# A change to a kernel

A Trainium2 kernel in raw Bass. Each change is traced through the code before it is run; then its result is given, and at the end why.

## The inputs

From the reference program:

~~~python
D_MODEL = 1024
BATCH = 1
SEQ = 256
DEPTH = 2
POOL_WINDOWS = (2, 4, 8, 16)
N_POOL_GROUPS = len(POOL_WINDOWS)
POOL_WIDTH = D_MODEL // 2
POOL_GROUP = POOL_WIDTH // N_POOL_GROUPS
RET_HEADS = 4
RET_QK_DIM = 64
RET_V_DIM = 128
RET_WIDTH = RET_HEADS * RET_V_DIM
RET_CHUNK = 128
ROPE_BASE = 10000.0
AB_SPLITS = (POOL_WIDTH,
             POOL_WIDTH + RET_HEADS * RET_QK_DIM,
             POOL_WIDTH + 2 * RET_HEADS * RET_QK_DIM,
             POOL_WIDTH + 2 * RET_HEADS * RET_QK_DIM + RET_WIDTH)
AB_IN = POOL_WIDTH + 2 * RET_HEADS * RET_QK_DIM + 2 * RET_WIDTH
AB_OUT_IN = POOL_WIDTH + RET_WIDTH
HGRN_HEADS = 8
HGRN_EXPAND = 128
HGRN_FDIM = HGRN_HEADS * HGRN_EXPAND
HGRN_V_DIM = D_MODEL // HGRN_HEADS
HGRN_CHUNK = 32
C_SPLITS = (HGRN_FDIM, 2 * HGRN_FDIM, 2 * HGRN_FDIM + D_MODEL)
C_IN = 2 * HGRN_FDIM + 2 * D_MODEL
PEER_HEADS = 8
PEER_NKEYS = 128
PEER_EXPERTS = PEER_NKEYS * PEER_NKEYS
PEER_KEY_DIM = 256
PEER_HALF = PEER_KEY_DIM // 2
def setup_inputs(seed=0):
    out = dict(first_inputs(seed))
    for name, value in second_inputs(seed + 1).items():
        if name != "x":
            out[name + "_2"] = value
    return out
def setup_inputs(seed=0):
    import zlib
    import numpy as np
    out = dict(_drawn_inputs(seed))
    spreads = {}
    factors = {'pool_scale': 3.306, 'ret_norm_g': 3.698, 'hgrn_norm_g': 4.118}
    for name, (base, spread) in spreads.items():
        noise = np.random.default_rng([zlib.crc32(name.encode()), seed]).standard_normal(out[name].shape)
        drawn = base * np.exp(spread * noise) if base else spread * noise
        out[name] = jnp.asarray(drawn.astype(out[name].dtype))
    for name, factor in factors.items():
        out[name] = (out[name] * factor).astype(out[name].dtype)
    return out
~~~

## The kernel

This version passes the check below. Parts that the changes do not touch are left out, as marked.

~~~python
from contextlib import ExitStack
import numpy as np
import concourse.bass as bass
from concourse import mybir
F32 = mybir.dt.float32
F32R = mybir.dt.float32r
BF16 = mybir.dt.bfloat16
U32 = mybir.dt.uint32
ALU = mybir.AluOpType
ACT = mybir.ActivationFunctionType
AX = mybir.AxisListType.X
P = 128
D = 1024
DC = D // P
T = 256
# ... lines 16 to 18 left out
SLOTS = 3
NEG = -3.0e38
HEADS = 8
HP = 2 * HEADS
KEYS = 128
TOPK = 16
EARLY = 80
EXP_AT = 72
SELS = HEADS * TOPK
UNROLL = 2 * SLOTS
PARTS = 3
GB = 4
BATCHES = T // GB
PER_TURN = 4
TURNS = BATCHES // PER_TURN
VREST = KEYS - SLOTS * TURNS
assert EARLY + SLOTS * TURNS == KEYS and VREST % SLOTS == 2
# ... lines 36 to 45 left out
STREAM = [("ab_in", 16, "col"), ("ab_out", 8, "row"),
          ("wq0", HP, "col"), ("u0", KEYS, "col"), ("v0", KEYS, "row"),
          ("c_in", 32, "col"), ("c_out", 8, "row"),
          ("wq1", HP, "col"), ("u1", KEYS, "col"), ("v1", KEYS, "row"),
          ("s_in", 44, "col"), ("s_out", 16, "row"),
          ("wq2", HP, "col"), ("u2", KEYS, "col"), ("v2", KEYS, "row")]
# ... lines 52 to 54 left out
class Slab:
    def __init__(self, base, turn=None):
        self.base, self.turn = base, turn
    def __add__(self, n):
        return Slab(self.base + n, self.turn)
    def __sub__(self, n):
        return Slab(self.base - n, self.turn)
    @property
    def slot(self):
        return self.base % SLOTS
    def index(self, less=0):
        n = self.base - less
        return n if self.turn is None else self.turn * SLOTS + n
    def round(self, times=1, more=0):
        n = (self.base // SLOTS) * times + more
        return n if self.turn is None else self.turn * times + n
class Steps:
    def __init__(self, eng, sem):
        self.eng, self.sem, self.n = eng, sem, 0
    def do(self, ins):
        ins.then_inc(self.sem, 1)
        self.n += 1
    def join(self):
        self.eng.wait_ge(self.sem, self.n)
class Kernel:
    def __init__(self, nc, ctx, dram, out, stages):
        self.nc, self.d, self.out = nc, dram, out
        self.stages = stages
        self.first, self.kind, self.cols_before = {}, [], [0]
        self.count = {}
        for name, n, kind in STREAM:
# ... lines 86 to 89 left out
            for _ in range(n):
                self.kind.append(kind)
                self.cols_before.append(self.cols_before[-1] + (kind == "col"))
        self.total = len(self.kind)
        def sb(name, shape, dt=F32):
            return ctx.enter_context(nc.sbuf_tensor(name, shape, dt))
        def ps(name, shape):
            return ctx.enter_context(nc.psum_tensor(name, shape, F32))
        self.sem_names = []
        def sem(name):
            self.sem_names.append(name)
            return ctx.enter_context(nc.semaphore(name))
        self.ring = [sb(f"ring{i}", [P, D]) for i in range(SLOTS)]
        self.w_hi = [sb(f"w_hi{i}", [P, D], F32R) for i in range(SLOTS)]
        self.w_lo = [sb(f"w_lo{i}", [P, D], F32R) for i in range(SLOTS)]
        self.x_hi = sb("x_hi", [P, DC, TM], F32R)
        self.x_lo = sb("x_lo", [P, DC, TM], F32R)
        self.h = sb("h_tok", [P, NT, D])
        self.big = sb("work", [P, KEYS * T])
        self.c_hi = [sb(f"c_hi{i}", [P, T], F32R) for i in range(SLOTS)]
        self.c_lo = [sb(f"c_lo{i}", [P, T], F32R) for i in range(SLOTS)]
        self.oh1_room = sb("onehot_i1", [P, 2, GB, P])
        self.oh2_room = sb("gated_onehot_i2", [P, 2, GB, P])
        room = self.oh1_room[:, :, :, :].rearrange("p j t i -> p (j t i)")
        self.oh1 = room[:, 0:GB * P].bitcast(BF16).rearrange("p (j t i) -> p j t i", j=2, t=GB)
        self.gate = room[:, GB * P:GB * P + PARTS * T // 2].bitcast(BF16).rearrange("p (n t) -> p n t", n=PARTS)
# ... lines 116 to 124 stand in the diff
        self.small = sb("small", [P, 128])
        self.col = [ps(f"col{i}", [P, 512]) for i in range(SLOTS)]
        self.misc = ps("misc", [P, 512])
        self.acc = [ps(f"acc{i}", [P, 512]) for i in range(4)]
        self.load = [sem(f"slab_loaded{i}") for i in range(SLOTS)]
        self.hi = [sem(f"hi_ready{i}") for i in range(SLOTS)]
        self.lo = [sem(f"lo_ready{i}") for i in range(SLOTS)]
        self.used = sem("slab_used")
        self.evac = sem("column_evacuated")
# ... lines 134 to 136 left out
        self.dve_step = sem("dve_step")
# ... lines 138 to 144 left out
        self.norms = self.norms_before(None)
        self.var = sem("variance_ready")
        self.sq = sem("squares_ready")
        self.std = sem("std_ready")
        self.stored = sem("output_stored")
        self.keys = sem("keys_loaded")
        self.s_full = sem("scores_full")
        self.s_evac = sem("scores_evacuated")
        self.m_ready = sem("gate_max_subtracted")
# ... lines 154 to 160 stand in the diff
        self.coef_h = sem("coef_hi_ready")
        self.mload = [sem(f"mixer_const{i}_loaded") for i in range(3)]
        self.m = {name: sem(name) for name in (
            "pool_ready", "pool_mixed", "rope_ready", "ret_scores", "ret_probs", "ret_out", "ret_y", "ret_yT",
            "y_ready",
            "c_lb", "c_lbe", "c_f", "c_logf", "c_b", "c_exps", "c_diff", "c_expdiff", "c_kout", "c_koutT", "c_ktok", "c_qk", "c_scores", "c_probs",
            "c_state_psum", "c_state", "c_out", "c_msq", "c_y", "c_yT",
            "s_conv", "s_silu", "s_xsT", "s_xtok", "s_dt", "s_dtb", "s_exps", "s_w", "s_ln", "s_a", "s_cs", "s_diff", "s_exp2", "s_xdt", "s_btokT", "s_btok", "s_cb", "s_cbm",
            "s_st", "s_state", "s_yoff", "s_yoffd", "s_am", "s_seg", "s_E", "s_P", "s_ydiag", "s_ysum", "s_gated", "s_msq", "s_y", "s_yT")}
    def cols(self, s):
        n = self.cols_before[s.base]
        return n if s.turn is None else s.turn * SLOTS + n
    def after_s(self, name):
        return "s" in self.stages and self.stages.index("s") < self.stages.index(name)
    def rows_in_slot(self, s, more=0):
        n = sum(self.kind[m] == "row" for m in range(s.slot, s.base, SLOTS)) + more
        return n if s.turn is None else s.turn + n
    def rows(self, s, more=0):
        n = s.base - self.cols_before[s.base] + more
        return n if s.turn is None else s.turn * SLOTS + n
    def norms_before(self, stage):
        n = 0
        for name in self.stages:
            if name == stage:
                return n
            n += 2 if name == "s" else 1
        return n
# ... lines 188 to 193 stand in the diff
    def next(self, sem, n=1):
        self.skip(sem, n)
        self.eng.wait_ge(sem, self.seen[sem.name])
    def skip(self, sem, n):
        self.seen[sem.name] = self.seen.get(sem.name, 0) + n
    def count(self, sem):
        return self.seen.get(sem.name, 0)
G_AT = (0, 2 * D, 4 * D)
# ... lines 202 to 204 left out
QT = EARLY * T
SCORES = QT + HP * T
KEYT = SCORES + NT * HP * KEYS
# ... lines 208 to 210 left out
assert KEYT + HP * KEYS <= KEYS * T
def view(t, at, *shape, p=P):
    n = int(np.prod(shape))
    v = t[0:p, at:at + n]
    if len(shape) == 1:
        return v
    names = "abcd"[:len(shape)]
    sizes = dict(zip(names[1:], shape[1:], strict=True))
    return v.rearrange(f"p ({' '.join(names)}) -> p {' '.join(names)}", **sizes)
class Lay:
    def __init__(self, k, at, end=KEYS * T):
        self.k, self.at, self.end = k, at, end
    def __call__(self, *shape, p=P):
        v = view(self.k.big, self.at, *shape, p=p)
        self.at += int(np.prod(shape))
        assert self.at <= self.end, (self.at, self.end)
        return v
def slab_view(k, s):
    return (k.w_hi[s.slot][:, :].rearrange("p (c n) -> p c n", c=DC),
            k.w_lo[s.slot][:, :].rearrange("p (c n) -> p c n", c=DC))
def sync_program(k, sp):
# ... lines 232 to 236 left out
    def put(name, s, n):
        if s.turn is not None or s.base >= SLOTS:
            sp.wait_ge(k.lo[s.slot], s.round())
        src = k.d[name][:, n, :] if name[0] == "v" else k.d[name][n, :, :]
        sp.dma_start(k.ring[s.slot][:, :], src).then_inc(k.load[s.slot], 16)
    def stream(name):
        first, count = k.first[name], k.count[name]
# ... lines 244 to 247 left out
        with sp.Fori(0, rounds) as i:
# ... lines 249 to 252 left out
    def row(name, dst, i, sem):
        src = k.d[name][i:i + 1, :]
        sp.dma_start(dst, src.to_broadcast([P, src.shape[1]])).then_inc(sem, 16)
    def norm_param(slot, gain, bias=None):
        row(gain[0], view(k.big, G_AT[slot], D), gain[1], k.param[slot])
        if bias:
            row(bias[0], view(k.big, G_AT[slot] + D, D), bias[1], k.param[slot])
    def load(dst, name, i):
        sp.dma_start(dst, k.d[name]).then_inc(k.mload[i], 16)
    def keys(layer):
        if k.norms_before(f"peer{layer}"):
            sp.wait_ge(k.h_ready, k.norms_before(f"peer{layer}"))
        sp.dma_start(view(k.big, KEYT, HP, KEYS), k.d["keys"][layer]).then_inc(k.keys, 16)
    def peer(layer):
        stream(f"wq{layer}")
        keys(layer)
        stream(f"u{layer}")
        stream(f"v{layer}")
        last = Slab(k.first[f"v{layer}"] + KEYS - 1)
        sp.wait_ge(k.coef[last.slot], k.rows_in_slot(last, 1))
# ... lines 273 to 315 left out
def split_rest(k, eng, s):
    eng.wait_ge(k.hi[s.slot], s.round(1, 1))
    eng.tensor_tensor(k.w_lo[s.slot][:, :], k.ring[s.slot][:, :], k.w_hi[s.slot][:, :].bitcast(F32),
                      ALU.subtract).then_inc(k.lo[s.slot], 1)
def gpsimd_program(k, pool):
    def run(name, at, rounds):
        with pool.Fori(0, rounds) as i:
            for p in range(SLOTS):
                split_rest(k, pool, Slab(k.first[name] + at + p, i))
    def run_third(name, at, rounds):
        with pool.Fori(0, rounds) as i:
# ... lines 327 to 333 left out
    def peer(layer):
        stage(f"wq{layer}", HP)
        u, v = f"u{layer}", f"v{layer}"
        stage(u, KEYS)
        run(v, 0, TURNS)
        some(v, KEYS - VREST, KEYS - VREST + 2)
        run_third(v, KEYS - VREST + 2, VREST // SLOTS)
# ... lines 341 to 346 left out
class Tensor:
    def __init__(self, k, pe):
        self.k, self.pe, self.w = k, pe, Waits(pe)
    def split_matmuls(self, out, a, b, start, stop, **kw):
        pe = self.pe
        pe.matmul(out, a[0], b[0], start=start, stop=False, **kw)
        pe.matmul(out, a[0], b[1], start=False, stop=False, **kw)
        return pe.matmul(out, a[1], b[0], start=False, stop=stop, **kw)
    def slab_ready(self, s):
        self.pe.wait_ge(self.k.lo[s.slot], s.round(1, 1))
# ... lines 357 to 360 left out
    def features(self, s, n=T):
        k = self.k
        self.bank_free(s)
        self.slab_ready(s)
        hi, lo = slab_view(k, s)
        for c in range(DC):
            ins = self.split_matmuls(k.col[s.slot][:, 0:n], (hi[:, c, :], lo[:, c, :]),
                                     (k.x_hi[:, c, 0:n], k.x_lo[:, c, 0:n]), c == 0, c == DC - 1)
        ins.then_inc(k.used, 1)
    def tokens(self, s, at=0):
# ... lines 371 to 374 left out
        for t in range(NT):
            for c in range(DC):
                cut = slice(at + t * P, at + (t + 1) * P)
                ins = self.split_matmuls(k.col[s.slot][:, t * P:(t + 1) * P],
# ... lines 379 to 381 left out
    def rows(self, s, y_hi, y_lo, start, stop):
        k = self.k
        self.slab_ready(s)
        for t in range(NT):
            for half in range(2):
                cut, n = slice(t * P, (t + 1) * P), slice(half * 512, (half + 1) * 512)
                ins = self.split_matmuls(k.acc[t * 2 + half][:, :], (y_hi[:, cut], y_lo[:, cut]),
                                         (k.w_hi[s.slot][:, n], k.w_lo[s.slot][:, n]), start, stop,
                                         skip_group_check=True)
        ins.then_inc(k.used, 1)
    def transpose_x(self, src, meta):
        k, pe = self.k, self.pe
        for b in range(4):
            for c in range(2):
                for t in range(NT):
                    ins = pe.transpose(k.acc[b][:, c * T + t * P:c * T + (t + 1) * P],
                                       src[t][:, (2 * b + c) * P:(2 * b + c + 1) * P], k.ident[:, :])
            ins.then_inc(k.xt, 1)
        if meta is not None:
            for c in range(DC):
                ins = pe.transpose(k.misc[:, c * META:(c + 1) * META], meta[:, c * P:(c + 1) * P],
                                   k.ident[0:META, 0:META])
            ins.then_inc(k.xt, 1)
    def peer(self, layer):
        k, pe, w = self.k, self.pe, self.w
        first = k.first[f"wq{layer}"]
        for n in range(HP):
            self.features(Slab(first + n))
        q = view(k.big, QT, HP, T)
        keys = view(k.big, KEYT, HP, KEYS)
        w.next(k.keys, 16)
        pe.wait_ge(k.evac, k.cols_before[first + HP])
        for t in range(NT):
            for quad in range(4):
                if t:
                    w.next(k.s_evac)
                for j in range(4):
                    hp = quad * 4 + j
                    ins = pe.matmul(k.acc[quad][:, j * KEYS:(j + 1) * KEYS], q[:, hp, t * P:(t + 1) * P],
# ... lines 421 to 423 left out
        first = k.first[f"u{layer}"]
        with pe.Fori(0, EARLY // SLOTS) as i:
            for p in range(SLOTS):
                self.features(Slab(first + p, i))
        for n in range(EARLY - EARLY % SLOTS, EARLY):
            self.features(Slab(first + n))
        w.next(k.routed, NT)
        r = Route(k)
        for t in range(NT):
            pe.transpose(k.misc[:, t * P:(t + 1) * P], r.i1[t], k.ident[:, :])
# ... lines 434 to 466 stand in the diff
        with pe.Fori(0, VREST // SLOTS) as i:
            for p in range(SLOTS):
                self.row_slab(Slab(at + 2 + p, i))
    def row_slab(self, s, start=False, stop=False):
        k = self.k
        self.pe.wait_ge(k.coef[s.slot], k.rows_in_slot(s, 1))
        self.rows(s, k.c_hi[s.slot], k.c_lo[s.slot], start, stop)
    def row_stage(self, name, count):
        for n in range(count):
            self.row_slab(Slab(self.k.first[name] + n), n == 0, n == count - 1)
# ... lines 477 to 495 left out
class Scalar:
    AHEAD = SLOTS
    def __init__(self, k, act):
        self.k, self.act, self.w = k, act, Waits(act)
        self.own = Steps(act, k.act_step)
    def split_lead(self, s):
        k, act = self.k, self.act
        if s.turn is None and s.base >= k.total:
            return
        if s.turn is not None or s.base >= SLOTS:
            act.wait_ge(k.used, s.index(SLOTS - 1))
        act.wait_ge(k.load[s.slot], s.round(16, 16))
        act.activation(k.w_hi[s.slot][:, :], k.ring[s.slot][:, :], ACT.Copy).then_inc(k.hi[s.slot], 1)
    def column(self, s, dst, func=ACT.Copy, n=T, src=None):
        k, act = self.k, self.act
        act.wait_ge(k.used, s.index(-1))
        src = k.col[s.slot][:, 0:n] if src is None else src(k.col[s.slot])
        act.activation(dst, src, func).then_inc(k.evac, 1)
        self.split_lead(s + self.AHEAD)
    def row_slabs(self, name, count):
        for n in range(count):
            self.split_lead(Slab(self.k.first[name] + n + self.AHEAD))
    def lead_x(self, meta=False):
        k, act, w = self.k, self.act, self.w
        at = META if meta else 0
        for b in range(4):
            w.next(k.xt)
            act.activation(k.x_hi[:, 2 * b:2 * b + 2, at:at + T],
                           k.acc[b][:, :].rearrange("p (c t) -> p c t", c=2), ACT.Copy).then_inc(k.xhi, 1)
        if meta:
            w.next(k.xt)
            act.activation(k.x_hi[:, :, 0:META], k.misc[:, 0:DC * META].rearrange("p (c t) -> p c t", c=DC),
                           ACT.Copy).then_inc(k.xhi, 1)
# ... lines 529 to 533 left out
    def rms(self, srcs, ready=None):
# ... lines 535 to 537 left out
        for n, src in enumerate(srcs):
            rows = src.shape[0]
# ... lines 540 to 547 left out
    def peer(self, layer):
        k, act, w = self.k, self.act, self.w
        first = k.first[f"wq{layer}"]
# ... lines 551 to 553 left out
        scores = view(k.big, SCORES, NT, HP * KEYS)
        for t in range(NT):
            for quad in range(4):
                w.next(k.s_full)
                act.activation(scores[:, t, quad * 512:(quad + 1) * 512], k.acc[quad][:, :], ACT.Copy)\
                   .then_inc(k.s_evac, 1)
        first = k.first[f"u{layer}"]
        act_of = view(k.big, 0, KEYS, T)
        def expert(n, s):
            self.column(s, act_of[:, n, :], ACT.Gelu)
        with act.Fori(0, EXP_AT // UNROLL) as i:
            for p in range(UNROLL):
                expert(i * UNROLL + p, Slab(first + p, i * 2))
        r = Route(k)
        for t in range(NT):
            w.next(k.m_ready)
            act.activation(r.gate[t], r.gate[t], ACT.Exp).then_inc(k.e_ready, 1)
# ... lines 571 to 587 stand in the diff
        self.gate = [lay(SELS) for _ in range(NT)]
        self.i1 = [lay(SELS) for _ in range(NT)]
        self.i2 = [lay(SELS) for _ in range(NT)]
        self.top = lay(HP, TOPK)
        self.itop = lay(HP, TOPK).bitcast(U32)
        self.itop_f = lay(HP, TOPK)
        self.pos = lay(HEADS, TOPK).bitcast(U32)
        self.half = lay(HEADS, TOPK).bitcast(U32)
        self.half_f = lay(SELS)
        self.sums = [lay(HEADS) for _ in range(NT)]
class Vector:
    def __init__(self, k, dve):
        self.k, self.dve, self.w = k, dve, Waits(dve)
        self.own = Steps(dve, k.dve_step)
    def rest_x(self, meta=False):
        k, dve, w = self.k, self.dve, self.w
        at = META if meta else 0
        for b in range(4):
            w.next(k.xhi)
            cut = (slice(None), slice(2 * b, 2 * b + 2), slice(at, at + T))
            dve.tensor_tensor(k.x_lo[cut], k.acc[b][:, :].rearrange("p (c t) -> p c t", c=2),
                              k.x_hi[cut].bitcast(F32), ALU.subtract).then_inc(k.x_ready, 1)
        if meta:
            w.next(k.xhi)
            dve.tensor_tensor(k.x_lo[:, :, 0:META], k.misc[:, 0:DC * META].rearrange("p (c t) -> p c t", c=DC),
                              k.x_hi[:, :, 0:META].bitcast(F32), ALU.subtract).then_inc(k.x_ready, 1)
    def add_residual(self, last, alpha, ready=None):
        k, dve = self.k, self.dve
        ready = k.summed if ready is None else ready
        dve.wait_ge(k.used, last + 1)
        for t in range(NT):
            for half in range(2):
                part = k.h[:, t, half * 512:(half + 1) * 512]
                ins = dve.scalar_tensor_tensor(part, part, alpha, k.acc[t * 2 + half][:, :], ALU.mult, ALU.add)
# ... lines 622 to 628 left out
    def layer_norm(self, slot):
        k, dve, own = self.k, self.dve, self.own
# ... lines 631 to 641 left out
        for t in range(NT):
            own.do(dve.tensor_scalar(k.h[:, t, :], k.h[:, t, :], mean_var[:, t, 0:1], k.small[:, 12 + t:13 + t],
                                     ALU.subtract, ALU.mult))
        own.join()
        self.w.next(k.param[slot], 32)
        gain, bias = view(k.big, G_AT[slot], D), view(k.big, G_AT[slot] + D, D)
# ... lines 648 to 650 left out
        for t in range(NT):
            ins = dve.tensor_tensor(k.h[:, t, :], k.h[:, t, :], bias, ALU.add)
        ins.then_inc(k.h_ready, 1)
        self.w.next(k.h_ready)
    def rms_norm(self, slot, meta=None):
        k, dve, own = self.k, self.dve, self.own
# ... lines 657 to 661 left out
        self.w.next(k.param[slot], 16)
        gain = view(k.big, G_AT[slot], D)
# ... lines 664 to 671 left out
    def coef(self, src, s):
        k, dve = self.k, self.dve
        dve.wait_ge(k.used, s.index(SLOTS - 1))
        dve.tensor_copy(k.c_hi[s.slot][:, :], src).then_inc(k.coef_h, 1)
        dve.wait_ge(k.coef_h, k.rows(s, 1))
        dve.tensor_tensor(k.c_lo[s.slot][:, :], src, k.c_hi[s.slot][:, :].bitcast(F32),
                          ALU.subtract).then_inc(k.coef[s.slot], 1)
    def top16(self, rows, top, index):
        dve, own = self.dve, self.own
# ... lines 681 to 695 left out
    def route(self, t):
        k, dve, own = self.k, self.dve, self.own
        r = Route(k)
        scores = view(k.big, SCORES, NT, HP, KEYS)
# ... lines 700 to 703 left out
        shape = [P, HEADS, TOPK, TOPK]
        own.do(dve.tensor_tensor(cand.rearrange("p h (a b) -> p h a b", a=TOPK),
                                 halves[:, :, 0, :].unsqueeze(3).to_broadcast(shape),
                                 halves[:, :, 1, :].unsqueeze(2).to_broadcast(shape), ALU.add))
        own.join()
        best = r.gate[t].rearrange("p (h k) -> p h k", h=HEADS)
# ... lines 710 to 712 left out
        dve.tensor_tensor(best, best, r.sums[t].unsqueeze(2).to_broadcast([P, HEADS, TOPK]), ALU.subtract)\
# ... lines 714 to 716 left out
        for half, dst in enumerate((r.i1[t], r.i2[t])):
# ... lines 718 to 724 left out
            own.do(dve.tensor_tensor(pick.rearrange("p h k a -> p (h k) a"),
                                     r.half_f.unsqueeze(2).to_broadcast([P, SELS, TOPK]),
                                     k.iota[:, 0:TOPK].unsqueeze(1).to_broadcast([P, SELS, TOPK]), ALU.is_equal))
            own.join()
            own.do(dve.tensor_tensor(pick, pick, places[:, :, half, :].unsqueeze(2).to_broadcast(shape), ALU.mult))
# ... lines 730 to 732 left out
    def peer(self, layer):
        k, dve, w, own = self.k, self.dve, self.w, self.own
# ... lines 735 to 737 left out
            self.route(t)
        for t in range(NT):
            w.next(k.e_ready)
            gate = r.gate[t].rearrange("p (h k) -> p h k", h=HEADS)
            own.do(dve.tensor_reduce(r.sums[t], gate, AX, ALU.add))
            own.join()
            own.do(dve.reciprocal(r.sums[t], r.sums[t]))
            own.join()
# ... lines 746 to 816 stand in the diff
                    split_rest(k, dve, Slab(first + at + 2 + p, i))
                self.coef(experts[:, i * SLOTS + (at + 2 + p), :], Slab(first + at + 2 + p, i))
        if layer < 2:
            self.add_residual(k.first[f"v{layer}"] + KEYS - 1, DN_ALPHA)
        else:
            self.add_residual(k.first[f"v{layer}"] + KEYS - 1, 1.0, k.rms_in)
def vector_program(k, dve):
    e = Vector(k, dve)
# ... lines 825 to 827 left out
    e.own.do(dve.tensor_copy(k.iota_b[:, :], k.iota[:, :]))
# ... lines 829 to 844 left out
def scalar_program(k, act):
    e = Scalar(k, act)
    tiles = [k.h[:, t, :] for t in range(NT)]
    for s in range(Scalar.AHEAD):
        e.split_lead(Slab(s))
# ... lines 850 to 867 left out
class MixAB:
# ... lines 869 to 871 left out
    def __init__(self, k):
# ... lines 873 to 881 left out
        self.win = [lay(POOLG, self.PAD + T) for _ in range(2)]
        self.pooled = lay(POOLG, T)
        self.x = [lay(2, T) for _ in range(2)]
        self.prod = [lay(2, T) for _ in range(4)]
        self.rot = [lay(2, T) for _ in range(2)]
# ... lines 887 to 894 left out
    def tensor(self, e):
        k, pe, w = self.k, e.pe, e.w
        m = k.m
        first = k.first["ab_in"]
        for n in range(8):
            e.features(Slab(first + n))
# ... lines 901 to 905 left out
        for g in range(POOLG):
            ins = pe.matmul((k.misc, k.col[2])[g // 2][:, g % 2 * T:(g % 2 + 1) * T], self.pool_w[:, g, :],
# ... lines 908 to 910 left out
        for h in range(RH):
            rows = slice(h * self.HALF, (h + 1) * self.HALF)
            for src, to, out in ((0, slice(0, T), slice(0, T)), (1, slice(P, T), slice(T, T + P))):
                for half in range(2):
                    r = self.rot[half]
                    ins = pe.matmul(k.acc[h][:, out], r[rows, 1, src * P:(src + 1) * P], r[rows, 0, to],
                                    start=half == 0, stop=half == 1)
            ins.then_inc(m["ret_scores"], 1)
        for h in range(RH):
            w.next(m["ret_probs"])
            cut = slice(h * P, (h + 1) * P)
            pe.matmul(k.col[0][:, cut], self.probs[:, h, 0:P], self.v[:, 0, cut], start=True, stop=True)
            pe.matmul(k.col[1][:, cut], self.probs[:, h, P:2 * P], self.v[:, 0, cut], start=True, stop=False)
            ins = pe.matmul(k.col[1][:, cut], self.probs[:, h, 2 * P:], self.v[:, 1, cut], start=False, stop=True)
        ins.then_inc(m["ret_out"], 1)
        w.next(m["ret_y"])
        for j in range(4):
            for t in range(NT):
                ins = pe.transpose((k.misc, k.col[2])[j // 2][:, j % 2 * T + t * P:j % 2 * T + (t + 1) * P],
# ... lines 930 to 933 left out
    def scalar(self, e):
        k, act, w = self.k, e.act, e.w
        first = k.first["ab_in"]
# ... lines 937 to 947 left out
        for b in range(2):
            w.next(k.m["ret_yT"])
            act.activation(self.y[:, 4 + 2 * b:6 + 2 * b, :],
                           (k.misc, k.col[2])[b][:, :].rearrange("p (c t) -> p c t", c=2), ACT.Copy)\
               .then_inc(k.m["y_ready"], 1)
    def vector(self, e):
        k, dve, w, own = self.k, e.dve, e.w, e.own
        m = k.m
        first = k.first["ab_in"]
# ... lines 957 to 971 left out
        dve.tensor_tensor(self.pooled, self.pooled, self.u[:, :, self.PAD:], ALU.subtract)\
           .then_inc(m["pool_ready"], 1)
        dve.wait_ge(k.evac, first + 8)
        for n, (half, table) in enumerate(((0, self.cos), (1, self.sin), (1, self.cos), (0, self.sin))):
            own.do(dve.tensor_tensor(self.prod[n], self.x[half], table.unsqueeze(1).to_broadcast([P, 2, T]),
                                     ALU.mult))
        own.join()
        own.do(dve.tensor_tensor(self.rot[0], self.prod[0], self.prod[1], ALU.subtract))
        dve.tensor_tensor(self.rot[1], self.prod[2], self.prod[3], ALU.add).then_inc(m["rope_ready"], 1)
        w.next(m["pool_mixed"])
        for g in range(POOLG):
            own.do(dve.tensor_scalar(self.y[:, g, :], (k.misc, k.col[2])[g // 2][:, g % 2 * T:(g % 2 + 1) * T],
                                     self.pool_scale[:, g:g + 1], None, ALU.mult))
        for h in range(RH):
            w.next(m["ret_scores"])
            dve.tensor_tensor(self.probs[:, h, :], k.acc[h][:, 0:3 * P], self.decay[:, h, :], ALU.mult)\
               .then_inc(m["ret_probs"], 1)
        dve.wait_ge(k.evac, first + 16)
        own.do(dve.tensor_tensor(self.g, self.g, self.gain.unsqueeze(1).to_broadcast([P, NT, RH * P]), ALU.mult))
        w.next(m["ret_out"])
        for t in range(NT):
            for h in range(RH):
                own.do(dve.bn_stats(self.stats[:, t, h, :], k.col[t][:, h * P:(h + 1) * P]))
# ... lines 995 to 1010 left out
        first = k.first["ab_out"]
# ... lines 1012 to 1015 left out
class MixC:
# ... lines 1017 to 1019 left out
        self.banks = [*k.col, k.misc]
# ... lines 1021 to 1048 left out
        first = k.first["c_in"]
# ... lines 1050 to 1098 left out
    def scalar(self, e):
        k, act, w = self.k, e.act, e.w
        m = k.m
        first = k.first["c_in"]
# ... lines 1103 to 1114 left out
        act.activation(self.f, self.b, ACT.Exp, scale=-1.0).then_inc(m["c_exps"], 1)
# ... lines 1116 to 1134 left out
        for b in range(4):
            w.next(m["c_yT"])
            act.activation(self.yT[:, 2 * b:2 * b + 2, :], self.banks[b][:, :].rearrange("p (c t) -> p c t", c=2),
                           ACT.Copy).then_inc(m["y_ready"], 1)
    def vector(self, e):
        k, dve, w, own = self.k, e.dve, e.w, e.own
        m = k.m
        before = k.cols_before[k.first["c_in"]]
# ... lines 1143 to 1157 left out
        dve.wait_ge(k.evac, before + 8)
# ... lines 1159 to 1170 left out
        last = self.b_last.rearrange("p h n -> p (h n)")
# ... lines 1172 to 1176 left out
        dve.wait_ge(k.evac, before + 16)
# ... lines 1178 to 1181 left out
        for b in range(4):
            w.next(m["c_scores"])
            t, h = divmod(4 * b, CH)
            dve.copy_predicated(self.probs[:, t, h:h + 4, :], self.causal.unsqueeze(1).to_broadcast([P, 4, P]),
                                self.banks[b][:, :].rearrange("p (h c) -> p h c", h=4)).then_inc(m["c_probs"], 1)
# ... lines 1187 to 1198 left out
        dve.wait_ge(k.evac, before + 32)
# ... lines 1200 to 1212 left out
        first = k.first["c_out"]
# ... lines 1214 to 1217 left out
class MixS:
    XS = SW // P
    CONVS = XS + 2 * SG
    TAPS, SC_TAPS = 4, 3
# ... lines 1222 to 1228 left out
        self.banks = [*k.col, k.misc]
# ... lines 1230 to 1235 left out
        self.after = lay(P)
# ... lines 1237 to 1252 left out
        at = low.at
# ... lines 1254 to 1273 left out
    def tensor(self, e):
        k, pe, w = self.k, e.pe, e.w
        m = k.m
        first = k.first["s_in"]
# ... lines 1278 to 1295 left out
        for n in range(self.CONVS):
# ... lines 1297 to 1299 left out
            if n == 4:
                w.next(m["s_a"])
                for t in (0, 1, self.M):
                    _, rows = self.tile(t)
# ... lines 1304 to 1322 left out
        for t in range(NT):
            cut, _ = self.tile(t)
# ... lines 1325 to 1330 left out
        for t, source in ((0, self.M), (1, 0)):
            _, rows = self.tile(source)
# ... lines 1333 to 1341 left out
            cut, _ = self.tile(t)
# ... lines 1343 to 1374 left out
        banks = [*self.banks, k.acc[0], k.acc[1]]
# ... lines 1376 to 1383 left out
    def scalar(self, e):
        k, act, w = self.k, e.act, e.w
        m = k.m
        first = k.first["s_in"]
# ... lines 1388 to 1397 left out
        for n in range(self.CONVS):
# ... lines 1399 to 1403 left out
            if n == 1:
                w.next(m["s_dtb"])
                act.activation(self.a_log, self.a_log, ACT.Exp).then_inc(m["s_exps"], 1)
                act.activation(self.t[1], self.t[0], ACT.Exp, scale=-1.0).then_inc(m["s_exps"], 1)
# ... lines 1408 to 1422 left out
        for b, t in enumerate((0, self.M)):
            w.next(m["s_btokT"])
            _, rows = self.tile(t)
            act.activation(self.btok[0:rows, b, :], k.acc[b][0:rows, :], ACT.Copy).then_inc(m["s_btok"], 1)
# ... lines 1427 to 1441 left out
        banks = [*self.banks, k.acc[0], k.acc[1]]
        for b in range(6):
            w.next(m["s_yT"])
            act.activation(self.yT[:, 2 * b:2 * b + 2, :], banks[b][:, :].rearrange("p (c t) -> p c t", c=2),
                           ACT.Copy).then_inc(m["y_ready"], 1)
# ... lines 1447 to 1450 left out
    def vector(self, e):
        k, dve, w, own = self.k, e.dve, e.w, e.own
        m = k.m
        before = k.cols_before[k.first["s_in"]]
# ... lines 1455 to 1461 left out
        def part(out, t):
# ... lines 1463 to 1472 left out
        def conv(n):
            dve.wait_ge(k.evac, before + n + 1)
# ... lines 1475 to 1477 left out
            last = self.TAPS - 1
# ... lines 1479 to 1548 left out
        dve.wait_ge(k.evac, before + self.CONVS + 3 * self.SC)
# ... lines 1550 to 1563 left out
        for t in range(NT):
            w.next(m["s_cb"])
            dve.tensor_tensor(self.cb[:, t, :, :], k.acc[2 + t][:, :].rearrange("p (g l) -> p g l", g=SG),
                              self.tri.unsqueeze(1).to_broadcast([P, SG, P]), ALU.mult).then_inc(m["s_cbm"], 1)
# ... lines 1568 to 1619 left out
        dve.wait_ge(k.evac, before + k.count["s_in"])
# ... lines 1621 to 1633 left out
        first = k.first["s_out"]
# ... lines 1635 to 1639 left out
def build(nc, dram, out, stages):
    with ExitStack() as ctx:
# ... lines 1642 to 1644 left out
        def _(sp):
            sync_program(k, sp)
        @block.gpsimd
        def _(pool):
            gpsimd_program(k, pool)
        @block.scalar
        def _(act):
            scalar_program(k, act)
        @block.tensor
        def _(pe):
            tensor_program(k, pe)
        @block.vector
        def _(dve):
# ... lines 1658 to 1735 left out
~~~

## The check

Each version is built for the chip and then run in the instruction-level simulator with its race detector on. The run must end, and the outputs must be finite and agree with the reference within bounds. A version can fail by a data race, a semaphore race, a deadlock, NaN or inf, wrong values, a read of memory that it has not written, or a refusal by the build. The simulator fills memory that was never written with NaN and refuses most reads of bytes that still belong to an earlier tile. The race detector takes semaphore waits and drains, with what follows from them, as order. Queue order serves between TensorE's matmuls and transposes, except in the row-tile case below; on another engine it does not order a compute instruction's write after an earlier compute instruction's read, whatever the distance. It also counts as data races, when nothing orders them, two engines on one PSUM bank and 32-partition quadrant, reads included; two matmuls from different row tiles of one tiling mode into one bank and quadrant; and two Pool instructions in which different Q7 cores both read or both write the same 16 partitions, the cores being counted from each operand's start partition. A wait on an engine's compute instruction covers its earlier compute instructions. Most reads of SBUF or PSUM bytes last written under another tensor's name are refused, padding included.

## Change 1, to the kernel above

~~~diff
--- before.py
+++ after.py
@@ -116,9 +116,10 @@
         room = self.oh2_room[:, :, :, :].rearrange("p j t i -> p (j t i)")
         self.oh2 = room[:, 0:GB * PARTS * EARLY].bitcast(BF16)\
             .rearrange("p (j t n i) -> p j t n i", j=2, t=GB, n=PARTS)
+        self.rest = room[:, 0:T]
         self.i1 = sb("i1", [P, T], BF16)
+        self.neg_i1 = sb("neg_i1", [P, T])
         self.i2 = sb("i2", [P, T])
-        self.rest = sb("gate_rest", [P, T])
         self.ident = sb("ident", [P, P])
         self.iota = sb("iota", [P, P])
         self.iota_b = sb("iota_bf16", [P, P], BF16)
@@ -154,7 +155,10 @@
         self.e_ready = sem("gate_exp_ready")
         self.routed = sem("routed")
         self.rt = sem("routing_transposed")
-        self.oh_ready = sem("onehots_ready")
+        self.i1_ready = sem("neg_i1_ready")
+        self.oh_ready = sem("vector_onehots_ready")
+        self.oh1_abs = sem("onehot_distance")
+        self.oh1_ready = sem("scalar_onehot_ready")
         self.g_full = sem("gate_matrix_full")
         self.g_used = sem("gate_matrix_used")
         self.coef = [sem(f"coef_ready{i}") for i in range(SLOTS)]
@@ -188,6 +192,15 @@
     def gates_before(self, layer, late):
         peers = sum(name[:4] == "peer" for name in self.stages[:self.stages.index(f"peer{layer}")])
         return (2 * peers + late) * BATCHES
+    def scalar_onehots(self, layer, late, turn, j):
+        before = self.gates_before(layer, 0) // 2 + self.gates_before(layer, 0) // 4
+        if late:
+            return turn * PER_TURN + (BATCHES // 2 + before + j + 1)
+        return turn * 2 + (before + (j + 1) // 2)
+    def gate_pass(self, layer, late):
+        if late:
+            return [*self.col, self.misc], EARLY, KEYS - EARLY, self.gates_before(layer, 1)
+        return self.acc, 0, EARLY, self.gates_before(layer, 0)
 class Waits:
     def __init__(self, eng):
         self.eng, self.seen = eng, {}
@@ -434,33 +447,32 @@
             pe.transpose(k.acc[0][:, t * P:(t + 1) * P], r.gate[t], k.ident[:, :])
             ins = pe.transpose(k.acc[0][:, T + t * P:T + (t + 1) * P], r.i2[t], k.ident[:, :])
         ins.then_inc(k.rt, 1)
-        def gates(b, j, banks, width, g0, wait=True):
-            pe.wait_ge(k.oh_ready, b + (g0 + 1))
+        def gates(i, j, late, wait=True):
+            banks, _, width, g0 = k.gate_pass(layer, late)
+            pe.wait_ge(k.oh_ready, i * PER_TURN + (g0 + j + 1))
+            if late or j % 2:
+                pe.wait_ge(k.oh1_ready, k.scalar_onehots(layer, late, i, j))
             if wait:
-                pe.wait_ge(k.g_used, b + (g0 - PER_TURN + 1))
+                pe.wait_ge(k.g_used, i * PER_TURN + (g0 + j - PER_TURN + 1))
             for t in range(GB):
                 for n in range(PARTS):
                     ins = pe.matmul(banks[j][:, t * width:(t + 1) * width], k.oh1[:, j % 2, t, :],
                                     k.oh2[:, j % 2, t, n, 0:width], start=n == 0, stop=n == PARTS - 1)
             ins.then_inc(k.g_full, 1)
-        def turn(slab, batch, *args, **kw):
+        def turn(i, slab, *args, **kw):
             for p in range(SLOTS):
                 slab(p)
-                gates(batch + p, p, *args, **kw)
-            gates(batch + SLOTS, SLOTS, *args, **kw)
-        g0 = k.gates_before(layer, 0)
-        early = (k.acc, EARLY, g0)
-        turn(lambda p: self.features(Slab(first + EARLY + p)), 0, *early, wait=False)
+                gates(i, p, *args, **kw)
+            gates(i, SLOTS, *args, **kw)
+        turn(0, lambda p: self.features(Slab(first + EARLY + p)), False, wait=False)
         with pe.Fori(0, TURNS - 1) as i:
-            turn(lambda p: self.features(Slab(first + EARLY + SLOTS + p, i)), i * PER_TURN + PER_TURN, *early)
+            turn(i + 1, lambda p: self.features(Slab(first + EARLY + SLOTS + p, i)), False)
         first = k.first[f"v{layer}"]
-        g0 = k.gates_before(layer, 1)
         pe.wait_ge(k.evac, k.cols_before[first])
-        pe.wait_ge(k.g_used, g0)
-        late = ([*k.col, k.misc], KEYS - EARLY, g0)
-        turn(lambda p: self.row_slab(Slab(first + p), start=p == 0), 0, *late, wait=False)
+        pe.wait_ge(k.g_used, k.gates_before(layer, 1))
+        turn(0, lambda p: self.row_slab(Slab(first + p), start=p == 0), True, wait=False)
         with pe.Fori(0, TURNS - 1) as i:
-            turn(lambda p: self.row_slab(Slab(first + SLOTS + p, i)), i * PER_TURN + PER_TURN, *late)
+            turn(i + 1, lambda p: self.row_slab(Slab(first + SLOTS + p, i)), True)
         at = first + KEYS - VREST
         for n in range(2):
             self.row_slab(Slab(at + n))
@@ -571,17 +583,50 @@
         for n in range(EXP_AT, EARLY):
             expert(n, Slab(first + n))
         w.next(k.rt)
-        with act.Fori(0, TURNS // 2) as i:
-            for p in range(UNROLL):
-                expert(i * UNROLL + (EARLY + p), Slab(first + EARLY + p, i * 2))
-        first = k.first[f"v{layer}"]
+        act.activation(k.neg_i1[:, :], k.misc[:, 0:T], ACT.Copy, scale=-1.0).then_inc(k.i1_ready, 1)
+        w.next(k.i1_ready)
+        def onehots(i, j, late, wait=True):
+            g0 = k.gates_before(layer, late)
+            if wait:
+                act.wait_ge(k.g_full, i * PER_TURN + (g0 + j - 1))
+            for t in range(GB):
+                at = bass.ds(i * PER_TURN * GB + (j * GB + t), 1)
+                act.activation(k.oh1[:, j % 2, t, :], k.iota_b[:, :], ACT.Abs, bias=k.neg_i1[:, at])\
+                   .then_inc(k.oh1_abs, 1)
+            act.wait_ge(k.oh1_abs, (k.scalar_onehots(layer, late, i, j)) * GB)
+            act.activation(k.oh1[:, j % 2, :, :], k.oh1[:, j % 2, :, :], ACT.Relu, bias=1.0, scale=-1.0)\
+               .then_inc(k.oh1_ready, 1)
+        def early(i, slab, wait=True):
+            for p in range(SLOTS):
+                expert(i * SLOTS + (EARLY + p), slab(p))
+                if p < 2:
+                    onehots(i, 2 * p + 1, 0, wait or p > 0)
+        early(0, lambda p: Slab(first + EARLY + p), wait=k.gates_before(layer, 0) > 0)
+        with act.Fori(0, TURNS - 1) as i:
+            early(i + 1, lambda p: Slab(first + EARLY + SLOTS + p, i))
+        first = k.first[f"v{layer}"] + self.AHEAD
+        onehots(0, 0, 1)
+        def late(i, slab, last=False):
+            self.split_lead(slab(0))
+            onehots(i, 1, 1)
+            onehots(i, 2, 1)
+            self.split_lead(slab(1))
+            onehots(i, 3, 1)
+            self.split_lead(slab(2))
+            if not last:
+                onehots(i + 1, 0, 1)
+        with act.Fori(0, TURNS - 1) as i:
+            late(i, lambda p: Slab(first + p, i))
+        last = first + (TURNS - 1) * SLOTS
+        late(TURNS - 1, lambda p: Slab(last + p), last=True)
+        at = first + KEYS - VREST
         for n in range(2):
-            self.split_lead(Slab(first + n + self.AHEAD))
-        with act.Fori(0, (KEYS - 2) // SLOTS - 1) as i:
+            self.split_lead(Slab(at + n))
+        with act.Fori(0, VREST // SLOTS - 1) as i:
             for p in range(SLOTS):
-                self.split_lead(Slab(first + 2 + self.AHEAD + p, i))
+                self.split_lead(Slab(at + 2 + p, i))
         for n in range(KEYS - SLOTS, KEYS):
-            self.split_lead(Slab(first + n + self.AHEAD))
+            self.split_lead(Slab(first + n))
 class Route:
     def __init__(self, k):
         lay = Lay(k, ROUTE)
@@ -746,71 +791,74 @@
             dve.tensor_tensor(gate, gate, r.sums[t].unsqueeze(2).to_broadcast([P, HEADS, TOPK]), ALU.mult)\
                .then_inc(k.routed, 1)
         w.next(k.rt)
-        own.do(dve.tensor_copy(k.i1[:, :], k.misc[:, 0:T]))
+        w.next(k.i1_ready)
+        own.do(dve.tensor_scalar(k.i1[:, :], k.neg_i1[:, :], -1.0, None, ALU.mult))
         own.do(dve.tensor_copy(k.i2[:, :], k.acc[0][:, T:2 * T]))
         rest = k.acc[0][:, 0:T]
         for n in range(PARTS):
             own.do(dve.tensor_copy(k.gate[:, n, :], rest))
             own.join()
             if n + 1 < PARTS:
-                own.do(dve.tensor_tensor(k.rest[:, :], rest, k.gate[:, n, :], ALU.subtract))
+                own.do(dve.tensor_tensor(k.rest, rest, k.gate[:, n, :], ALU.subtract))
                 own.join()
-                rest = k.rest[:, :]
+                rest = k.rest
         experts = view(k.big, 0, KEYS, T)
-        early = k.acc, 0, EARLY, k.gates_before(layer, 0)
-        late = [*k.col, k.misc], EARLY, KEYS - EARLY, k.gates_before(layer, 1)
         all_iota = k.iota_b[:, :].unsqueeze(1).to_broadcast([P, GB, P])
-        def onehots(b, j, banks, at, width, g0, wait=True):
+        def onehots(i, j, late, wait=True):
+            _, at, width, g0 = k.gate_pass(layer, late)
             if wait:
-                dve.wait_ge(k.g_full, b + (g0 - 1))
-            i1 = k.i1[:, bass.ds(b * GB, GB)].unsqueeze(2).to_broadcast([P, GB, P])
-            dve.tensor_tensor(k.oh1[:, j % 2, :, :], all_iota, i1, ALU.is_equal)
+                dve.wait_ge(k.g_full, i * PER_TURN + (g0 + j - 1))
+            slot, token = j % 2, i * PER_TURN * GB + j * GB
+            if not late and j % 2 == 0:
+                i1 = k.i1[:, bass.ds(token, GB)].unsqueeze(2).to_broadcast([P, GB, P])
+                dve.tensor_tensor(k.oh1[:, slot, :, :], all_iota, i1, ALU.is_equal)
+            shape = [P, PARTS, width]
             for t in range(GB):
-                sel = bass.ds(b * GB + t, 1)
-                shape = [P, PARTS, width]
-                ins = dve.scalar_tensor_tensor(k.oh2[:, j % 2, t, :, 0:width],
+                sel = bass.ds(token + t, 1)
+                ins = dve.scalar_tensor_tensor(k.oh2[:, slot, t, :, 0:width],
                                                k.iota_b[:, at:at + width].unsqueeze(1).to_broadcast(shape),
                                                k.i2[:, sel], k.gate[:, :, sel].to_broadcast(shape),
                                                ALU.is_equal, ALU.mult)
             ins.then_inc(k.oh_ready, 1)
-        def weigh(b, j, banks, at, width, g0):
-            dve.wait_ge(k.g_full, b + (g0 + 1))
-            part = experts[:, at:at + width, bass.ds(b * GB, GB)]
+        def weigh(i, j, late):
+            banks, at, width, g0 = k.gate_pass(layer, late)
+            dve.wait_ge(k.g_full, i * PER_TURN + (g0 + j + 1))
+            part = experts[:, at:at + width, bass.ds(i * PER_TURN * GB + j * GB, GB)]
             dve.tensor_tensor(part, part, banks[j][:, 0:GB * width].rearrange("p (t i) -> p i t", t=GB), ALU.mult)\
                .then_inc(k.g_used, 1)
         for j in range(2):
-            onehots(j, j, *early, wait=early[-1] > 0)
+            onehots(0, j, False, wait=k.gates_before(layer, 0) > 0)
         dve.wait_ge(k.evac, k.cols_before[k.first[f"u{layer}"] + EARLY])
         with dve.Fori(0, TURNS - 1) as i:
             for j in range(PER_TURN):
-                weigh(i * PER_TURN + j, j, *early)
-                onehots(i * PER_TURN + (j + 2), j, *early)
-        last = BATCHES - PER_TURN
+                weigh(i, j, False)
+                onehots(i, j + 2, False)
+        last = TURNS - 1
         for j in range(PER_TURN):
-            weigh(last + j, j, *early)
+            weigh(last, j, False)
             if j < 2:
-                onehots(last + j + 2, j, *early)
+                onehots(last, j + 2, False)
             else:
-                onehots(j - 2, j, *late)
-        dve.wait_ge(k.g_used, late[-1])
+                onehots(0, j - 2, True)
+        dve.wait_ge(k.g_used, k.gates_before(layer, 1))
         first = k.first[f"v{layer}"]
         for n in range(2):
             self.coef(experts[:, n, :], Slab(first + n))
         dve.wait_ge(k.evac, k.cols_before[first])
         with dve.Fori(0, TURNS - 1) as i:
             for j in range(PER_TURN):
-                weigh(i * PER_TURN + j, j, *late)
-                onehots(i * PER_TURN + (j + 2), j, *late)
+                weigh(i, j, True)
+                onehots(i, j + 2, True)
                 if j < SLOTS:
                     self.coef(experts[:, i * SLOTS + (j + 2), :], Slab(first + 2 + j, i))
         at = KEYS - VREST
         for j in range(PER_TURN):
-            weigh(last + j, j, *late)
+            weigh(last, j, True)
             if j < 2:
-                onehots(last + j + 2, j, *late)
+                onehots(last, j + 2, True)
             if j < SLOTS:
                 self.coef(experts[:, at - 1 + j, :], Slab(first + at - 1 + j))
-        dve.wait_ge(k.g_used, late[-1] + BATCHES)
+        dve.wait_ge(k.g_used, k.gates_before(layer, 1) + BATCHES)
         with dve.Fori(0, VREST // SLOTS) as i:
             for p in range(SLOTS):
                 if p < 2:
~~~

### Trace

1. Hunks in order.
 - Buffers: `k.rest` becomes `room[:, 0:T]` of `gated_onehot_i2`; `neg_i1` [P, 256] fp32 is new; `gate_rest` goes.
 - Semaphores: `i1_ready`, `oh1_abs`, `oh1_ready` are new.
 - Helpers: `scalar_onehots` gives counts, `gate_pass` gives banks, width and base.
 - PE: `gates` is indexed by (turn, j) and also waits `oh1_ready` when `late or j % 2`.
 - ACT: it reads `misc` into `neg_i1`, builds odd early and all late one-hots, and re-cuts its expert and v-slab loops.
 - DVE: `i1` comes from `neg_i1`; it writes `oh1` only for even early batches.

2. Space. `neg_i1` adds 1024 bytes per partition and `gate_rest` removes 1024. No growth.

3. Does `rest` clash with `oh2`? `oh2` uses fp32 words 0:960 of the room and `rest` words 0:256. DVE alone writes both, and `own.join()` follows each use of `rest`, the last `tensor_copy(k.gate[:, 2, :], rest)` included, before any one-hot. In a later layer PE's reads of `oh2` precede `g_full`, and the last `weigh(last, 3, True)` waited for all of it. The tensor name is the same for both views. Closed.

4. `misc` and `neg_i1`. ACT waits `rt`, then does `act.activation(k.neg_i1[:, :], k.misc[:, 0:T], ACT.Copy, scale=-1.0).then_inc(k.i1_ready, 1)`. DVE waits `rt` and `i1_ready`, then reads `neg_i1` and `acc[0]`; no engine shares `misc` with ACT. PE's first gate goes to `acc[0]` after `oh_ready`, which DVE raises after its `acc[0]` reads. PE's next printed write to `misc` is in the late pass, after `oh_ready` values that follow `i1_ready`. ACT also does `w.next(k.i1_ready)` before using `neg_i1` as bias. Next layer's rewrite of `neg_i1` follows ACT's own waits on `oh1_abs`, and DVE's old read precedes `m_ready` of the new layer, which ACT waits. Closed.

5. Values. Abs gives |iota − i1|, an integer up to 127, exact in bf16. Relu with `bias=1.0, scale=-1.0` gives 1 at distance 0 and 0 from distance 1 up. The Trainium skill (ScalarE page) gives `func(scale * in + bias)` with scale and bias as immediates or [128, 1] pointers, and lists abs and relu as present in every table set. Bias `neg_i1[:, at]` is [P, 1] fp32 in SBUF at a register offset; how the builder lowers it for ACT is unseen, though DVE takes `k.i2[:, sel]` in the same form. −(−i1) returns i1 exactly in bf16, and a −0.0 equals 0. `iota_b` is written by DVE at the start, long before the `m_ready` that ACT waits for.

6. Counts. Per layer ACT makes 2·16 = 32 early and 4·16 = 64 late one-hots, 96. `gates_before(layer, 0)` is 128p, so `before` is 64p + 32p = 96p. Early turn 0: j=1 gives 96p+1, j=3 gives 96p+2; turn 15, j=3 gives 96p+32. Late turn 0, j=0 gives 96p+33; turn 15, j=3 gives 96p+96. Program order on ACT is early 1, 3, 1, 3…, then late 0; 1, 2, 3, next 0…; it matches. Each makes four `oh1_abs` increments, and the wait is count·4, so Relu follows all four Abs. Only one engine increments each semaphore.

7. Is a slot overwritten while PE reads it? Batch b = 4i+j waits `g_full >= g0 + b - 1`, which is batch b−2 complete, same slot.
 - Layer 0, early (0,1) skips the wait: slot 1 is unused. Early (0,3) has `wait or p > 0` true and waits 2, so batch 1 is done.
 - Middle, turn 7, j=3: b=31, wait g0+30, batch 29 done.
 - Early to late: `onehots(0, 0, 1)` waits late g0 − 1, so early batch 62 is done; DVE's write of slot 0 for that batch precedes PE through `oh_ready`. Late (0,1) waits late g0, batch 63 done.
 - Late to next layer: DVE's even (0,0) waits g0 − 1, so late batch 62, written by ACT and waited by PE on `oh1_ready`, is done.
 ACT's in-place Relu precedes the next Abs on that slot through PE and `g_full`. No open order remains.

8. Does PE read a slot before it is full? Early even batches rely on `oh_ready`, whose incrementing instruction follows DVE's `oh1` write. Odd and late batches wait `oh1_ready`. `oh2` is always DVE's, covered by `oh_ready`.

9. Deadlock, early. PE turn 0: features 80, gates 0, features 81, gates 1, features 82, gates 2, gates 3. ACT: expert 80, one-hot 1, expert 81, one-hot 3 (needs `g_full` 2, that is gates 1), expert 82. Gates 1 needs one-hot 1, already made. Features 82 needs its slab led by expert 79. Gates 3 needs one-hot 3, which needs only gates 1. Turn 1: features 83 needs slab 83, led at expert 80; one-hot (1,1) needs `g_full` 4, before features 83 on PE; one-hot (1,3) needs 6, which is gates (1,1). Turn 15 has the same shape. Besides those on its own increments, DVE's printed early waits after `i1_ready` are on `g_full`, for gates whose DVE one-hots are already issued, and on the first 80 columns, so no cycle forms through it.

10. Deadlock, late. ACT: one-hot (0,0), lead v+3 (needs row v+0), one-hots 1 and 2, lead v+4 (row v+1), one-hot 3, lead v+5 (row v+2), one-hot (1,0).
 PE: row 0, gates 0, row 1, gates 1, row 2, gates 2, gates 3, row 3.
 One-hot 1 needs early batch 63; one-hot 2 needs late gates 0, which PE reaches with one-hot 0. Lead v+4 needs row 1, after gates 0. One-hot 3 needs gates 1, which has one-hot 1. One-hot (1,0) needs gates 2, which has one-hot 2. Row 2 needs `coef` from DVE after `weigh(0, 0)` and one-hot 2, both freed by gates 0. Row 3 needs lead v+3, already issued. In the last turn `last=True` omits one-hot (16,0), which PE never waits for. Closed.

11. Slab indices. Experts run 80–82, then 83 + 3i + p to 127 at i=14. Leads for v start at v+3: 16·3 = 48, then 2, then 25·3 = 75, then 3, total 128 as in the removed loops. `at` is v+3+48; the Fori ends at v+51+2+74 = v+127, and the last three are v+128 to v+130. Those exceed `total` only in the last layer, with `turn` None, so `split_lead` returns.

12. DVE conversions: `onehots(i, j + 2, …)` with j=3 gives token 16i+20, slot 1, wait 4i+g0+4, matching the old b = 4i+5. The straddling calls `onehots(0, j - 2, True)` cover late 0 and 1. `weigh` keeps the old values.

13. Weighing. No fault was met. The riskiest access is ACT's Abs into `oh1` slot 0 at the early-to-late seam, where DVE was the former writer; `act.wait_ge(k.g_full, i * PER_TURN + (g0 + j - 1))` closes it. The residual risk is an unseen builder limit on the register-offset bias or on ACT's registers. The forecast is a pass.

Verdict before the run: it passes the check (chance of passing: 84 in 100).

### Result

The version passed the check.

## Why change 1 passed

A near version failed with a data race:

~~~text
PsumBankConflict: PSUM bank conflict (core 0): Activation READ(misc) and the earlier DVE READ(misc) both use PSUM bank 3, partitions 0-31, and nothing orders them: the earlier instruction is DVE instruction #377 and engine Activation is only synchronized with DVE instructions through #376.
Prior Instruction I-12522 : DVE TensorCopy wait:S[routing_transposed]>=1 out=[dt.bfloat16@i1_set:[[256, 128], [1, 256]]] in=[dt.float32@misc_set:[[512, 128], [1, 256]]]  update:S[dve_step]++1
[cut]
~~~

From that version to this one:

~~~diff
--- before.py
+++ after.py
@@ -792,5 +792,6 @@
                .then_inc(k.routed, 1)
         w.next(k.rt)
-        own.do(dve.tensor_copy(k.i1[:, :], k.misc[:, 0:T]))
+        w.next(k.i1_ready)
+        own.do(dve.tensor_scalar(k.i1[:, :], k.neg_i1[:, :], -1.0, None, ALU.mult))
         own.do(dve.tensor_copy(k.i2[:, :], k.acc[0][:, T:2 * T]))
         rest = k.acc[0][:, 0:T]
~~~

The easiest break was PSUM `misc` just after the routing transpose. ACT now reads it in `act.activation(k.neg_i1[:, :], k.misc[:, 0:T], ACT.Copy, scale=-1.0)`, and with the old copy ACT and DVE would both start there on `rt` alone. In this version DVE runs `w.next(k.i1_ready)` and then takes `i1` from SBUF with `dve.tensor_scalar(k.i1[:, :], k.neg_i1[:, :], -1.0, None, ALU.mult)`. ACT is therefore the only reader of `misc` at that point, and DVE's read of `neg_i1` follows ACT's write.

The near version kept `own.do(dve.tensor_copy(k.i1[:, :], k.misc[:, 0:T]))`. Its message names that pair: the DVE TensorCopy I-12522, waiting only `S[routing_transposed]>=1`, and an Activation READ of `misc` on bank 3, partitions 0-31.

The rule comes from the message, the stated check and the Trainium skill's PSUM page: two engines may not touch one bank and quadrant unordered, reads included. That page reports the error for ScalarE-read against VectorE-read on trn2, so the near version would likely harm a chip run (not run).

In the kernel before the change the same `tensor_copy` stood safely, because ACT went from `w.next(k.rt)` to its experts with no read of `misc` there.

The trace in hindsight. The forecast was right. Step 4 decided it: it put DVE behind `i1_ready` and found that "no engine shares `misc` with ACT". Step 13 ranked the `oh1` seam as riskiest, while the near version broke at `misc`, which step 4 had already closed. The recount agrees: 96 one-hots per layer, 128 v leads, experts ending at 127, and `g_full` waits of g0+30 for turn 7, j=3 and g0−1 at the seam. The result settles, for the build and the simulator, step 5's doubt about the register-offset bias `k.neg_i1[:, at]` and step 13's about ACT's registers; both rested on unseen builder behaviour. Of DVE, step 9 spoke only of its printed early waits.

To carry over. When a change makes ScalarE read a PSUM bank that VectorE also reads, check that a wait orders the two reads, or that one engine takes the value from SBUF behind the other's semaphore.
